# A change to a kernel

A Trainium2 kernel in Tile for eight cores. Each change is traced through the code before it is run; then its result is given, and at the end why.

## The inputs

From the reference program:

~~~python
D_MODEL = 1024
BATCH = 1
SEQ = 128
DEPTH = 1
DEC_BATCH = 1
DEC_SEQ = 512
PAST_LEN = 128
GRID_W = 64
N_HEADS = 8
QK_NOPE = 64
QK_ROPE = 32
V_HEAD = 64
Q_LORA = 256
KV_LORA = 128
ROPE_AXIS = QK_ROPE // 2
ROPE_BASE = 10000.0
ATTN_SCALE = (QK_NOPE + QK_ROPE) ** -0.5
Q_BLOCK = 128
D_CONV = D_MODEL
CONV_W = 3
N_GROUPS = 4
EXP_PER_GROUP = 8
N_EXPERTS = N_GROUPS * EXP_PER_GROUP
TOP_K = 2
D_EXPERT = 256
EPS = 1e-6
IN_COLS = 3 * D_CONV + Q_LORA + KV_LORA + QK_ROPE + 2 * D_MODEL
kernel_name = "hybrid_dit_conv_mla_hmoe_step"
_drawn_inputs = setup_float32
def setup_float32(seed: int = 0) -> dict:
    key = jax.random.key(0)
    ks = jax.random.split(key, 32)
    f32 = jnp.float32
    def nrm(k, shape, scale):
        return jax.random.normal(k, shape, f32) * scale
    def gain(k, shape):
        return 1.0 + 0.05 * jax.random.normal(k, shape, f32)
    L = DEPTH
    return {
        'x_prompt': nrm(ks[0], (BATCH, SEQ, D_MODEL), 1.0),
        'x_sample': nrm(ks[1], (DEC_BATCH, DEC_SEQ, D_MODEL), 1.0),
        'cache_ckv': nrm(ks[2], (DEC_BATCH, DEPTH, PAST_LEN, KV_LORA), 1.0),
        'cache_krope': nrm(ks[3], (DEC_BATCH, DEPTH, PAST_LEN, QK_ROPE), 1.0),
        'c': nrm(ks[4], (DEC_BATCH, D_MODEL), 1.0),
        'c_ctx': nrm(ks[5], (D_MODEL,), 1.0),
        'norm1': gain(ks[6], (L, D_MODEL)),
        'w_ada': nrm(ks[7], (L, D_MODEL, 6 * D_MODEL), D_MODEL ** -0.5),
        'b_ada': nrm(ks[8], (L, 6 * D_MODEL), 0.02),
        'w_in': nrm(ks[9], (L, D_MODEL, IN_COLS), D_MODEL ** -0.5),
        'conv_w': nrm(ks[10], (L, CONV_W, D_CONV), CONV_W ** -0.5),
        'w_conv_out': nrm(ks[11], (L, D_CONV, D_MODEL), D_CONV ** -0.5),
        'q_norm': gain(ks[12], (L, Q_LORA)),
        'w_uq': nrm(ks[13], (L, Q_LORA, N_HEADS * (QK_NOPE + QK_ROPE)), Q_LORA ** -0.5),
        'kv_norm': gain(ks[14], (L, KV_LORA)),
        'w_ukv': nrm(ks[15], (L, KV_LORA, N_HEADS * (QK_NOPE + V_HEAD)), KV_LORA ** -0.5),
        'w_o': nrm(ks[16], (L, N_HEADS * V_HEAD, D_MODEL), (N_HEADS * V_HEAD) ** -0.5),
        'w_mix_out': nrm(ks[17], (L, D_MODEL, D_MODEL), D_MODEL ** -0.5),
        'norm2': gain(ks[18], (L, D_MODEL)),
        'w_grp': nrm(ks[19], (L, D_MODEL, N_GROUPS), D_MODEL ** -0.5),
        'w_exp': nrm(ks[20], (L, D_MODEL, N_EXPERTS), D_MODEL ** -0.5),
        'w_up': nrm(ks[21], (L, N_EXPERTS, D_MODEL, D_EXPERT), D_MODEL ** -0.5),
        'w_gate': nrm(ks[22], (L, N_EXPERTS, D_MODEL, D_EXPERT), D_MODEL ** -0.5),
        'w_down': nrm(ks[23], (L, N_EXPERTS, D_EXPERT, D_MODEL), D_EXPERT ** -0.5),
        'final_norm': gain(ks[24], (D_MODEL,)),
    }
def setup_float32(seed=0):
    import zlib
    import numpy as np
    out = dict(_drawn_inputs(seed))
    spreads = {}
    factors = {'cache_ckv': 3.464, 'cache_krope': 5.759, 'q_norm': 8.0}
    for name, (base, spread) in spreads.items():
        noise = np.random.default_rng([zlib.crc32(name.encode()), seed]).standard_normal(out[name].shape)
        drawn = base * np.exp(spread * noise) if base else spread * noise
        out[name] = __import__('jax').numpy.asarray(drawn.astype(out[name].dtype))
    for name, factor in factors.items():
        out[name] = (out[name] * factor).astype(out[name].dtype)
    return out
def setup_inputs():
    return {k: jnp.asarray(v).astype(jnp.bfloat16) for k, v in setup_float32(0).items()}
~~~

## The kernel

This version passes the check below. Parts that the changes do not touch are left out, as marked.

~~~python
import numpy as np
from concourse import mybir
import concourse.bass as bass
from concourse.kernels.custom_comms.mesh import tile_mesh_einops_device
from concourse.masks import make_identity
BF = mybir.dt.bfloat16
F32 = mybir.dt.float32
ACT = mybir.ActivationFunctionType
ALU = mybir.AluOpType
AX = mybir.AxisListType
G8 = [list(range(8))]
MESH = ("core_a", "core_b", "hbm")
EPS = 1e-6
SCALE = 96.0 ** -0.5
def input_shard_spec():
    return {
        "w_conv_out": (None, None, MESH),
        "w_o": (None, None, MESH),
        "w_uq": (None, None, MESH),
        "w_ukv": (None, None, MESH),
    }
def _tables():
# ... lines 23 to 46 left out
def kernel(tc, ins, outs):
    nc = tc.nc
    I32, U32, F16 = mybir.dt.int32, mybir.dt.uint32, mybir.dt.float16
    t_own, t_q, t_moe = _tables()
    d_own = nc.inline_tensor(t_own, name="rope_own")
    d_q = nc.inline_tensor(t_q, name="rope_q")
    d_moe = nc.inline_tensor(t_moe, name="moe_const")
    hd = nc.dram_tensor("h2_rows", [80, 8, 1024], BF)
    yd = nc.dram_tensor("y_rows", [640, 1024], BF)
    V, A, P = nc.vector, nc.scalar, nc.gpsimd
    class T:
        @staticmethod
        def matmul(*a, **kw):
            return tc.keep_in_program_order(nc.tensor.matmul(*a, **kw))
        @staticmethod
        def transpose(*a, **kw):
            return tc.keep_in_program_order(nc.tensor.transpose(*a, **kw))
    def mesh(out, in_, **kw):
        tile_mesh_einops_device(tc, out, in_, replica_groups=G8, **kw)
    with tc.sbuf_pool(name="sb", bufs=1) as sb, tc.psum_pool(name="ps", bufs=1) as pp:
        def S(shape, dt=BF, name=None, **kw):
            return sb.tile(shape, dt, name=name, **kw)
        def PB(name, dt=F32):
            return pp.tile([128, 1024], dt, name=name, tag="b2", bufs=3)
        def PS(name, dt=F32):
            return pp.tile([128, 512], dt, name=name, tag="b1", bufs=2)
        hist = []
        pin = tc.keep_in_program_order
        def behind(ins, prev):
            tc.add_manual_dep(ins.ins, prev.ins.name, mybir.DependencyInfo(mybir.DependencyClass.NoSync, mybir.DependencyReason.DATA), reason="issue order")
            return ins
        gate = [None]
        def load(dst, src, depth=3):
            d = nc.sync.dma_start(dst, src)
            if gate[0] is not None:
                tc.add_manual_dep(d.ins, gate[0].ins.name, mybir.DependencyInfo(mybir.DependencyClass.Sync, mybir.DependencyReason.DATA), reason="behind an exchange")
                gate[0] = None
            if len(hist) >= depth:
                tc.add_manual_dep(d.ins, hist[-depth].ins.name, mybir.DependencyInfo(mybir.DependencyClass.Sync, mybir.DependencyReason.DATA), reason="pace")
            hist.append(d)
            return d
        cr = S([16, 128], name="cr")
# ... lines 89 to 102 left out
        A.activation(tdum[:], mh[:], ACT.Tanh)
        def warm(n, big=False):
            pw = PB("pw") if big else PS("pw")
            for i in range(n):
                T.matmul(pw[:, 0:128], lhsT=ones[:], rhs=ones[:], start=True, stop=True)
        wa1 = S([128, 8, 256], name="wa1", tag="X9")
# ... lines 109 to 125 left out
        mc = S([128, 160], F32, name="mc")
        nc.sync.dma_start(mc[:], d_moe[:, :])
        wl = S([128, 8, 448], name="wl", tag="X6")
        for i in range(2):
            load(wl[:, 4 * i:4 * i + 4, 0:416], win[:, 4 * i:4 * i + 4, 3072:3488], 4)
        wcv = S([128, 3, 8, 128], name="wcv", tag="X7")
        for i in (1, 2, 0):
            for hf in range(2):
                load(wcv[:, i, 4 * hf:4 * hf + 4], win[:, 4 * hf:4 * hf + 4, bass.ds(pid * 128 + i * 1024, 128)])
        def rsqrt(y, ms):
            return P.tensor_tensor(y, ms, mh[0:y.shape[0], 0:y.shape[1]], ALU.pow)
        warm(28)
        pc = PS("pc", BF)
        T.transpose(pc[:, 0:16], cr[:], idb[0:16, 0:16])
        th = S([128, 16], F32, name="th")
        A.activation(th[:], pc[:, 0:16], ACT.Tanh, scale=0.5)
        sc32 = S([128, 16], F32, name="sc32")
        V.scalar_tensor_tensor(sc32[:], th[:], 1.0, pc[:, 0:16], ALU.add, ALU.mult)
        scT = S([128, 8, 4], name="scT")
        scv = sc32[:].rearrange("p (c k) -> p c k", c=2)
        schi = scT[:, :, 0:2].rearrange("p k c -> p c k")
        V.tensor_scalar(schi, scv, 0.5, None, ALU.mult)
        V.scalar_tensor_tensor(scT[:, :, 2:4].rearrange("p k c -> p c k"), scv, 0.5, schi, ALU.mult, ALU.subtract)
        def modpart(w, nm, tag, **kw):
            ps = PS(tag)
            for m in range(nm):
                for k in range(8):
                    T.matmul(ps[:, 4 * m:4 * m + 4], lhsT=w[:, k, m * 128:(m + 1) * 128], rhs=scT[:, k, :], start=(k == 0), stop=(k == 7))
            snd = S([128, nm * 4], F32, name=tag + "s")
            V.tensor_copy(snd[:], ps[:, 0:nm * 4])
            rcv = S([128, 8, nm * 4], F32, name=tag + "r")
            mesh(rcv[:], snd[:], repeat="R p f -> S p R f", **kw)
            return rcv
        def modsum(rcv, n, bias, name, prev=None):
            t = S([128, n, 2], F32, name=name)
            r4 = rcv[:].rearrange("p r (j c) -> p (r j) c", c=4)
            ins = V.tensor_tensor(t[:], r4[:, :, 0:2], r4[:, :, 2:4], ALU.add)
            if prev is not None:
                behind(ins, prev)
            V.tensor_tensor(t[:], t[:], bias.unsqueeze(2).broadcast_to([128, n, 2]), ALU.add)
            return t
        junk = S([128, 512], F32, name="junk")
        so = S([80, 2], F32, name="so")
        A.activation(junk[0:80, :], xo[:, 0:512], ACT.Square, scale=1.0 / 32, accum_out=so[:, 0:1])
        junk2 = S([80, 512], name="junk2", tag="tz")
        V.scalar_tensor_tensor(junk2[:], xo[:, 512:1024], 1.0 / 1024, xo[:, 512:1024], ALU.mult, ALU.mult, accum_out=so[:, 1:2])
        ro = S([80, 2], F32, name="ro")
        V.scalar_tensor_tensor(so[:, 0:1], so[:, 0:1], EPS, so[:, 1:2], ALU.add, ALU.add)
        rsqrt(ro[:, 0:1], so[:, 0:1])
        xon = S([80, 1024], F32, name="xon", tag="txon")
        A.activation(xon[:, 0:512], xo[:, 0:512], ACT.Copy, scale=ro[:, 0:1])
        V.tensor_scalar(xon[:, 512:1024], xo[:, 512:1024], ro[:, 0:1], None, ALU.mult)
        m1 = modpart(wa1, 2, "m1")
        pv = PS("pv", BF)
        T.transpose(pv[:, 0:128], vr[:], idb[:])
        vT = S([128, 128], F32, name="vT")
        V.tensor_copy(vT[:], pv[:, 0:128])
        pxo = PB("pxo")
        for k in range(8):
# ... lines 185 to 189 left out
        V.scalar_tensor_tensor(a1[:], mod1[:, 8:16, :], 1.0, vT[:, 48:56].unsqueeze(2).broadcast_to([128, 8, 2]), ALU.add, ALU.mult)
        def pyv(ps):
            return ps[:].rearrange("p (b f) -> p b f", b=2)[:, :, 0:320].rearrange("p b (k t) -> p b k t", k=4)
        hoT = S([128, 8, 80], name="hoT")
# ... lines 194 to 225 left out
        for i, src in enumerate((hoT, hoL)):
            for k in range(8):
                T.matmul(pl[0:80, 0:448], lhsT=src[:, k, :], rhs=wl[:, k, :], start=(i + k == 0), stop=(i + k == 8))
        sl = S([80, 2], F32, name="sl")
        A.activation(junk[0:80, 0:256], pl[0:80, 0:256], ACT.Square, scale=1.0 / 16, accum_out=sl[:, 0:1])
        A.activation(junk[0:80, 256:384], pl[0:80, 256:384], ACT.Square, scale=128.0 ** -0.5, accum_out=sl[:, 1:2])
        rl = S([80, 2], F32, name="rl")
        V.tensor_scalar(sl[:], sl[:], EPS, None, ALU.add)
        rl_i = rsqrt(rl[:], sl[:])
        lat = S([80, 512], F32, name="lat", tag="tlat")
        P.memset(lat[:, 384:448], 0.0)
        V.tensor_scalar(lat[:, 0:256], pl[0:80, 0:256], rl[:, 0:1], None, ALU.mult)
        V.tensor_scalar(lat[:, 256:384], pl[0:80, 256:384], rl[:, 1:2], None, ALU.mult)
        kt1 = S([80, 32], F32, name="kt1")
        kt2 = S([80, 32], F32, name="kt2")
# ... lines 241 to 251 left out
        gate[0] = V.tensor_tensor(latT[:], plt[:, 0:320].rearrange("p (b t) -> p b t", b=4), lgain[:].unsqueeze(2).broadcast_to([128, 4, 80]), ALU.mult)
# ... lines 253 to 273 left out
        def load_expert(g):
            for i, nm in enumerate(("w_gate", "w_up")):
                src = ins[nm][0, bass.ds(pid + g * 8, 1)].rearrange("o (k p) f -> (o p) k f", p=128)
                for hf in range(2):
                    load(wgu[:, g, i, 4 * hf:4 * hf + 4], src[:, 4 * hf:4 * hf + 4])
            src = ins["w_down"][0, bass.ds(pid + g * 8, 1)].rearrange("o (k p) d -> (o p) k d", p=128)
            for f in range(2):
                load(wdn[:, g, f], src[:, f])
# ... lines 282 to 286 left out
        warm(12)
        def proj(w, name, ps=None, ks=range(8)):
            ps = PB(name) if ps is None else ps
            for k in ks:
                T.matmul(ps[:, 0:512], lhsT=w[:, k, :], rhs=hT[:, :, k, 16:80], start=(k == 0), stop=(k == 7))
                T.matmul(ps[:, 512:640], lhsT=w[:, k, :], rhs=hT[:, :, k, 0:16], start=(k == 0), stop=(k == 7))
            return ps
        LO, HI = range(4), range(4, 8)
# ... lines 295 to 298 left out
        U = S([128, 644], F32, name="U", tag="f1")
# ... lines 300 to 302 left out
        V.tensor_tensor(U[:, 515:643], pu[:, 512:640], cg[:, 512:640], ALU.mult)
        qsw = wuq[:, :, 96:128].rearrange("p k (a h j) -> p k a h j", a=2, h=2)
        qrw = wuq[:, :, 64:96].rearrange("p k (a h j) -> p k a h j", a=2, h=2)
        for a in range(2):
            behind(P.tensor_scalar(qsw[:, :, a, 0, :], qrw[:, :, a, 1, :], -1.0, None, ALU.mult), rl_i)
            behind(P.tensor_copy(qsw[:, :, a, 1, :], qrw[:, :, a, 0, :]), rl_i)
        pct = PS("pct", BF)
        for b in range(2):
            T.transpose(pct[:, b * 128:(b + 1) * 128], cch[:, b * 128:(b + 1) * 128], idb[:])
# ... lines 312 to 336 left out
        oT = S([64, 640], name="oT")
        st = {}
        def s0(j):
            nk, k0 = (640, 0) if j < 4 else (128, 640)
            qs = slice(j * 128, (j + 1) * 128)
            pS = PB("pS")
            T.matmul(pS[:, 0:min(nk, 512)], lhsT=qa[:, qs], rhs=ka[:, k0:k0 + min(nk, 512)], start=True, stop=True)
            if nk > 512:
                T.matmul(pS[:, 512:640], lhsT=qa[:, qs], rhs=ka[:, 512:640], start=True, stop=True)
            mx = S([128, 4], F32, name="mx%d" % j)
            st["r", j] = V.tensor_reduce(mx[:, 0:1], pS[:, 0:nk], AX.X, ALU.max)
            V.tensor_scalar(mx[:, 1:2], mx[:, 0:1], -SCALE, None, ALU.mult)
            pn = S([128, 640], name="pn", tag="pn", bufs=2)
            A.activation(pn[:, 0:nk], pS[:, 0:nk], ACT.Exp, scale=SCALE, bias=mx[:, 1:2], accum_out=mx[:, 2:3])
            V.reciprocal(mx[:, 3:4], mx[:, 2:3])
            st[j] = (nk, k0, mx, pn)
        def s1(j):
            nk, k0, mx, pn = st[j]
            pt = pp.tile([128, 1024], BF, name="pt", tag="b1", bufs=2)
            for b in range(nk // 128):
                T.transpose(pt[:, b * 128:(b + 1) * 128], pn[:, b * 128:(b + 1) * 128], idb[:])
            pT = S([128, 640], name="pT", tag="pT", bufs=2)
            if j % 2:
                A.activation(pT[:, 0:nk], pt[:, 0:nk], ACT.Copy)
            else:
                V.tensor_copy(pT[:, 0:nk], pt[:, 0:nk])
            st[j] = (nk, k0, mx, pT)
        def s2(j):
            nk, k0, mx, pT = st[j]
            po = PS("po")
            for b in range(nk // 128):
                T.matmul(po[:, 0:64], lhsT=pT[:, b * 128:(b + 1) * 128], rhs=va[:, k0 // 128 + b, :], start=(b == 0), stop=(b == nk // 128 - 1))
            on = S([128, 64], name="on", tag="on", bufs=2)
            V.tensor_scalar(on[:], po[:, 0:64], mx[:, 3:4], None, ALU.mult)
            st[j] = on
        def s3(j):
            pot = PS("pot", BF)
            T.transpose(pot[0:64, 0:128], st[j][:], idb[:])
            st["o"] = V.tensor_copy(oT[:, j * 128:(j + 1) * 128], pot[0:64, 0:128])
        def z_out(pbg):
            z = S([128, 640], name="z", tag="tz")
            V.tensor_tensor(z[:, 0:512], pbg[:, 0:512], cv[:, 1:513], ALU.mult)
            V.tensor_tensor(z[:, 512:640], pbg[:, 512:640], cv[:, 515:643], ALU.mult)
            za = S([128, 8, 640], name="za", tag="X1")
            mesh(za[:], z[:], repeat="R p f -> S p R f")
            return za
        tg = S([128, 2, 640], F32, name="tg", tag="X7")
        def gate_out(i, ps):
            A.activation(tg[:, i, :], ps[:, 0:640], ACT.Tanh, scale=0.5)
        cv = S([128, 644], F32, name="cv", tag="f2")
        cs = S([128, 2, 642], F32, name="cs", tag="X6")
        A.activation(cv[:, 1:643], U[:, 1:643], ACT.Copy, scale=vT[:, 76:77])
        for i in range(2):
            A.activation(cs[:, i], U[:, 2 * i:642 + 2 * i], ACT.Copy, scale=vT[:, 75 + 2 * i:76 + 2 * i])
            P.tensor_tensor(cv[:, 1:643], cv[:, 1:643], cs[:, i], ALU.add)
        pf = {}
        def fill(w, name, q):
            if q == 0:
                pf[name] = PB(name)
            proj(w, name, pf[name], range(2 * q, 2 * q + 2))
        def fb(q):
            fill(wcv[:, 0], "pbg", q)
        def fg(i, q):
            fill(wg[:, i], "pg%d" % i, q)
            if q == 3:
                gate_out(i, pf["pg%d" % i])
        s0(0)
        s0(1)
        fb(0)
        fb(1)
        s1(0)
        s0(2)
# ... lines 409 to 427 left out
        s3(2)
        m2 = modpart(wa2, 4, "m2", stream="side")
        s2(4)
        s3(3)
        fg(1, 0)
        s3(4)
        oa = S([64, 8, 640], name="oa", tag="X3")
        mesh(oa[:], oT[:], repeat="R p f -> S p R f")
        mod2 = modsum(m2, 32, vT[:, 16:48], "mod2", st["o"])
        a2 = S([128, 8, 2], F32, name="a2")
        V.scalar_tensor_tensor(a2[:], mod2[:, 16:24, :], 1.0, vT[:, 56:64].unsqueeze(2).broadcast_to([128, 8, 2]), ALU.add, ALU.mult)
        def expand(src, mul, name):
            t = S([128, 8, 80], F32, name=name)
            for c, lo, hi in ((1, 0, 16), (0, 16, 80)):
                A.activation(t[:, :, lo:hi], src[:, :, c:c + 1].broadcast_to([128, 8, hi - lo]), ACT.Copy, scale=mul)
            return t
        g1e = expand(mod2[:, 0:8, :], 0.5, "g1e")
        s2e = expand(mod2[:, 8:16, :], 1.0, "s2e")
        a2e = expand(a2[:], 1.0, "a2e")
# ... lines 447 to 454 left out
        V.scalar_tensor_tensor(yc[:], tg[:, 0, :], 1.0, pyc[:, 0:640], ALU.add, ALU.mult)
        def natural(src, dst, nm):
            pn_ = PB(nm)
            for k in range(8):
                T.transpose(pn_[0:80, k * 128:(k + 1) * 128], src[:, k, :], idf[:])
            A.activation(dst, pn_[0:80, :], ACT.Copy)
# ... lines 461 to 479 left out
        s2n = S([80, 1024], F32, name="s2n", tag="X8")
# ... lines 481 to 486 left out
        V.tensor_copy(swr[:], psw[0:80, 0:36])
        natural(s2e, s2n[:], "pg2")
        ckp = S([128, 2, 128], name="ckp")
        for b in range(2):
            P.tensor_copy(ckp[:, b, :].rearrange("p (r t) -> p r t", r=8), la[:, :, 2 + b, 0:16])
        pck = PS("pck", BF)
        for b in range(2):
            T.transpose(pck[:, b * 128:(b + 1) * 128], ckp[:, b, :], idb[:])
        cko = S([128, 256], name="cko")
        V.tensor_copy(cko[:], pck[:, 0:256])
        nc.sync.dma_start(outs[2][0, 0], cko[:, 0:128])
        nc.sync.dma_start(outs[3][0, 0], cko[:, 192:224])
        x2 = S([128, 8, 80], F32, name="x2", tag="X9")
        tb = S([128, 8, 80], name="tb")
        sq = S([128, 8, 80], name="sq")
        t2 = S([128, 8, 80], F32, name="t2", tag="f2")
        for b in range(2):
            bs = slice(4 * b, 4 * b + 4)
            py = PS("py")
            for j in range(4):
                for k in range(8):
                    T.matmul(py[:, j * 80:j * 80 + 80], lhsT=wmx[:, k, (4 * b + j) * 128:(4 * b + j + 1) * 128], rhs=ma[:, k, :], start=(k == 0), stop=(k == 7))
            V.tensor_tensor(x2[:, bs, :], py[:, 0:320].rearrange("p (k t) -> p k t", k=4), g1e[:, bs, :], ALU.mult)
            V.tensor_tensor(x2[:, bs], x2[:, bs], xoT[:, bs], ALU.add)
            x2_i = A.activation(sq[:, bs], x2[:, bs], ACT.Square, scale=1.0 / 32)
        for b in range(2):
            bs = slice(4 * b, 4 * b + 4)
            pin(V.tensor_tensor(t2[:, bs], x2[:, bs], a2e[:, bs], ALU.mult))
            behind(A.activation(tb[:, bs], t2[:, bs], ACT.Copy), x2_i)
        pr = PS("pr")
        for k in range(8):
            T.matmul(pr[0:80, 0:1], lhsT=sq[:, k, :], rhs=ones[:, 0:1], start=(k == 0), stop=(k == 7))
        plg = PS("plg")
        for k in range(8):
            T.matmul(plg[0:80, 0:36], lhsT=tb[:, k, :], rhs=wr[:, k, :], start=(k == 0), stop=(k == 7))
        pt2 = PB("pt2")
        for k in range(8):
            T.transpose(pt2[0:80, k * 128:(k + 1) * 128], t2[:, k, :], idf[:])
        r2 = S([80, 2], F32, name="r2")
# ... lines 526 to 533 left out
        ml = S([80, 32], F32, name="ml")
        V.tensor_tensor(ml[:].rearrange("p (g e) -> p g e", g=4), lg[:, 4:36].rearrange("p (g e) -> p g e", g=4), gmk[:].unsqueeze(2).broadcast_to([80, 4, 8]), ALU.add)
        t8 = S([80, 8], F32, name="t8")
        V.max(t8[:], ml[:])
        msend = S([80, 8, 4], F32, name="msend")
        V.tensor_scalar(msend[:].rearrange("p e g -> p g e"), ml[:].rearrange("p (g e) -> p g e", g=4), t8[:, 1:2], None, ALU.is_ge)
        CA = S([80, 12, 4], F32, name="CA")
        P.memset(CA[:, 0:4], 0.0)
        mk = CA[:, 4:12]
        mesh(mk, msend[:], rearrange="R p S f -> S p R f", stream="side")
        hn = S([80, 1024], name="hn", tag="X6")
        for b in range(2):
            bs = slice(512 * b, 512 * b + 512)
            gate[0] = pin(V.scalar_tensor_tensor(hn[:, bs], pt2[0:80, bs], r2[:, 1:2], s2n[:, bs], ALU.mult, ALU.add))
        mesh(hd[:, :, :], hn[:], repeat="R p f -> S p R f")
        load_expert(3)
        ngm = S([80, 1], F32, name="ngm")
        V.tensor_scalar(ngm[:], gm[:], -1.0, None, ALU.mult)
        ge = S([80, 4], F32, name="ge")
        gs = S([80, 1], F32, name="gs")
        A.activation(ge[:], lg[:, 0:4], ACT.Exp, bias=ngm[:], accum_out=gs[:])
        dl = S([80, 1], F32, name="dl")
        V.tensor_tensor(dl[:], t8[:, 0:1], t8[:, 1:2], ALU.subtract)
        w1 = S([80, 1], F32, name="w1")
        A.activation(w1[:], dl[:], ACT.Tanh, scale=0.5)
        pgi = S([80, 1], F32, name="pgi")
        wgt2 = S([80, 2], F32, name="wgt2")
        i8 = S([80, 8], U32, name="i8")
        i8f = S([80, 2], F32, name="i8f")
        c1 = S([80, 2, 32], F32, name="c1")
        wsum = S([80, 8], F32, name="wsum")
        dg = S([80, 8, 80], name="dg")
        def combine_weights():
            pin(V.reciprocal(pgi[:], gs[:]))
            pin(V.max_index(i8[:], t8[:], ml[:]))
            V.tensor_copy(i8f[:], i8[:, 0:2])
            V.tensor_scalar(w1[:], w1[:], 0.5, 0.5, ALU.mult, ALU.add)
            V.tensor_scalar(wgt2[:, 0:1], w1[:], pgi[:], None, ALU.mult)
            V.tensor_tensor(wgt2[:, 1:2], pgi[:], wgt2[:, 0:1], ALU.subtract)
            for j in range(2):
                V.tensor_scalar(c1[:, j], mc[0:80, 112:144], i8f[:, j:j + 1], wgt2[:, j:j + 1], ALU.is_equal, ALU.mult)
            V.tensor_reduce(wsum[:], c1[:].rearrange("p j (g e) -> p e (j g)", g=4), AX.X, ALU.add)
            for r in range(8):
                V.tensor_scalar(dg[:, r, :], idb[0:80, 0:80], wsum[:, r:r + 1], None, ALU.mult)
        x2n = S([80, 1024], F32, name="x2n", tag="X5")
        fge = S([128, 8, 80], F32, name="fge", tag="f4")
        V.tensor_copy(fge[:], vT[:, 64:72].unsqueeze(2).broadcast_to([128, 8, 80]))
        natural(g2e, gfn[:, 0], "pg2")
        natural(fge, gfn[:, 1], "pfg")
        natural(x2, x2n[:], "px2")
        CB = S([80, 12, 4], F32, name="CB")
        CC = S([80, 12, 4], F32, name="CC")
        P.memset(CB[:, 0:4], 0.0)
        P.memset(CC[:, 0:4], 0.0)
        iot = S([80, 640], F16, name="iot")
        P.iota(iot[:], [[1, 640]], base=1, channel_multiplier=0, allow_small_or_imprecise_dtypes=True)
        idw = S([80, 8, 2], F16, name="idw")
        P.tensor_copy(idw[:], mc[0:80, 80:96].rearrange("p (c r) -> p r c", c=2))
        tot = S([80, 4], F32, name="tot")
        V.tensor_reduce(tot[:], mk.rearrange("p r g -> p g r"), AX.X, ALU.add)
        ppos = PS("ppos")
        T.matmul(ppos[0:80, 0:4], lhsT=mc[0:80, 0:80], rhs=tot[:], start=True, stop=True)
        T.matmul(ppos[:, 4:8], lhsT=onf[:], rhs=tot[:], start=True, stop=True)
        V.tensor_tensor(CB[:, 4:12], CA[:, 4:12], CA[:, 3:11], ALU.add)
        V.tensor_tensor(CC[:, 4:12], CB[:, 4:12], CB[:, 2:10], ALU.add)
        V.tensor_tensor(CB[:, 4:12], CC[:, 4:12], CC[:, 0:8], ALU.add)
        qs1 = S([80, 8, 4], F32, name="qs1")
        V.tensor_tensor(qs1[:], CB[:, 3:11], ppos[0:80, 0:4].unsqueeze(1).broadcast_to([80, 8, 4]), ALU.add)
        qs = S([80, 5, 8], F32, name="qs")
        V.scalar_tensor_tensor(qs[:, 0:4].rearrange("p g r -> p r g"), qs1[:], 1.0, mk, ALU.add, ALU.mult)
        oh = S([80, 5, 8, 128], F16, name="oh", tag="X3")
        hg = S([128, 5, 1024], name="hg", tag="X2")
        hy = S([128, 2, 4, 1024], name="hy", tag="X4")
        hgT, ysc = hy[:, 0], hy[:, 1]
        scats = []
        hrows = hd[:, :, :].rearrange("p r f -> (p r) f")
        ppid = PS("ppid")
        def index(c, j, q, ps):
            V.tensor_tensor(oh[:, c], iot[:, j * 128:(j + 1) * 128].unsqueeze(1).broadcast_to([80, 8, 128]), q.unsqueeze(2).broadcast_to([80, 8, 128]), ALU.is_equal)
            for r in range(8):
                T.matmul(ps, lhsT=oh[:, c, r, :], rhs=idw[:, r, :], start=(r == 0), stop=(r == 7))
            nm = "%d_%d" % (c, j)
            ix = S([128, 2], U32, name="ix" + nm)
            V.tensor_tensor(ix[:], ps[:, 0:2], mc[:, 96:98], ALU.add)
            gat = P.indirect_dma_start(hg[:, c, :], None, hrows, bass.IndirectOffsetOnAxis(ap=ix[:, 0:1], axis=0), bounds_check=639, oob_is_err=False)
            return ix, gat
        def a1_rows(c):
            b = c % 4
            pt = pp.tile([128, 1024], BF, name="pt", tag="b1", bufs=2)
            for k in range(8):
                T.transpose(pt[:, k * 128:(k + 1) * 128], hg[:, c, k * 128:(k + 1) * 128], idb[:])
            V.tensor_copy(hgT[:, b, 0:512], pt[:, 0:512])
            A.activation(hgT[:, b, 512:1024], pt[:, 512:1024], ACT.Copy)
        def a2_up(c, wgu_k):
            b = c % 4
            pgu = PB("pgu")
            for k in range(8):
                T.matmul(pgu[:, 0:512], lhsT=hgT[:, b, k * 128:(k + 1) * 128], rhs=wgu_k(k), start=(k == 0), stop=(k == 7))
            eth = S([128, 256], F32, name="eth", tag="eth", bufs=2)
            A.activation(eth[:], pgu[:, 0:256], ACT.Tanh, scale=0.5)
            V.scalar_tensor_tensor(eth[:], eth[:], 1.0, pgu[:, 0:256], ALU.add, ALU.mult)
            ea = S([128, 256], name="ea", tag="ea", bufs=2)
            V.scalar_tensor_tensor(ea[:], eth[:], 0.5, pgu[:, 256:512], ALU.mult, ALU.mult)
            return ea
        def b1_mid(ea):
            pa = PS("pa", BF)
            for f in range(2):
                T.transpose(pa[:, f * 128:(f + 1) * 128], ea[:, f * 128:(f + 1) * 128], idb[:])
            eT = S([128, 256], name="eT", tag="eT", bufs=2)
            V.tensor_copy(eT[:], pa[:, 0:256])
            return eT
        def b2_down(c, eT, ix, wdn_f, last):
            b = c % 4
            for hf in range(2):
                py_ = PB("py_")
                for f in range(2):
                    T.matmul(py_[:, 0:512], lhsT=eT[:, f * 128:(f + 1) * 128], rhs=wdn_f(f, hf), start=(f == 0), stop=(f == 1))
                if hf == 0:
                    A.activation(ysc[:, b, 0:512], py_[:, 0:512], ACT.Copy)
                else:
                    V.tensor_copy(ysc[:, b, 512:1024], py_[:, 0:512])
            sc = P.indirect_dma_start(yd[:, :], bass.IndirectOffsetOnAxis(ap=ix[:, 1:2], axis=0), ysc[:, b, :], None, bounds_check=639, oob_is_err=False)
            if not last:
                for o in scats:
                    tc.declare_no_dep(sc.ins, o.ins, reason="disjoint rows")
                scats.append(sc)
        def wg_of(g):
            return lambda k: wgu[:, g, :, k, :]
        def wd_of(g):
            return lambda f, hf: wdn[:, g, f, hf * 512:(hf + 1) * 512]
        wg_fl = lambda k: wgu[:, bass.ds(fexp, 1), :, k, :].rearrange("p o c f -> p (o c) f")
        wd_fl = lambda f, hf: wdn[:, bass.ds(fexp, 1), f, hf * 512:(hf + 1) * 512].rearrange("p o d -> p (o d)")
        idx = [index(0, 0, qs[:, 0], ppid[:, 0:2])]
        warm(24, True)
        idx.append(index(1, 0, qs[:, 1], ppid[:, 4:6]))
        warm(24, True)
        fl = S([128, 5, 4], F32, name="fl")
        fs = S([128, 4], F32, name="fs")
        V.tensor_tensor(fl[:, 0], ppos[:, 4:8], mc[:, 102:106], ALU.add)
        V.tensor_reduce(fs[:, 0:1], fl[:, 0], AX.X, ALU.max)
        V.tensor_scalar(fl[:, 1], fl[:, 0], fs[:, 0:1], None, ALU.is_equal)
        xi = S([1, 2], I32, name="xi")
        V.tensor_tensor(fl[:, 2], fl[:, 1], mc[:, 106:110], ALU.mult)
        V.tensor_reduce(fs[:, 1:2], fl[:, 2], AX.X, ALU.add)
        V.tensor_copy(xi[:, 0:1], fs[0:1, 1:2])
        idx.append(index(2, 0, qs[:, 2], ppid[:, 8:10]))
        a1_rows(0)
        idx.append(index(3, 0, qs[:, 3], ppid[:, 12:14]))
        eas, eTs = {}, {}
        eas[0] = a2_up(0, wg_of(0))
        a1_rows(1)
        V.tensor_tensor(qs1[:], qs[:, 0:4].rearrange("p g r -> p r g"), fl[0:80, 1].unsqueeze(1).broadcast_to([80, 8, 4]), ALU.mult)
        V.tensor_reduce(qs[:, 4].unsqueeze(2), qs1[:], AX.X, ALU.add)
        idx.append(index(4, 1, qs[:, 4], ppid[:, 16:18]))
        fexp = None
        for c in range(1, 6):
            if c == 4:
                fexp = nc.tensor.value_load(xi[0:1, 0:1], min_val=0, max_val=3)
            if c < 5:
                eas[c] = a2_up(c, wg_of(c) if c < 4 else wg_fl)
            eTs[c - 1] = b1_mid(eas[c - 1])
            if c < 4:
                a1_rows(c + 1)
            b2_down(c - 1, eTs[c - 1], idx[c - 1][0], wd_of(c - 1) if c < 5 else wd_fl, False)
            if c == 1:
                combine_weights()
        V.scalar_tensor_tensor(fl[:, 3], fl[:, 1], -128.0, ppos[:, 4:8], ALU.mult, ALU.add)
        V.tensor_scalar(fl[:, 4], fl[:, 3], 128.5, None, ALU.is_gt)
        for j in (2, 3, 4):
            V.scalar_tensor_tensor(fl[:, 4], fl[:, 3], 128.0 * j + 0.5, fl[:, 4], ALU.is_gt, ALU.add)
        V.tensor_tensor(fl[:, 2], fl[:, 4], mc[:, 98:102], ALU.mult)
        V.tensor_reduce(fs[:, 2:3], fl[:, 2], AX.X, ALU.add)
        V.tensor_copy(xi[:, 1:2], fs[0:1, 2:3])
        qo = S([80, 4, 8], F32, name="qo")
        V.scalar_tensor_tensor(qo[:], fl[0:80, 1].unsqueeze(2).broadcast_to([80, 4, 8]), -128.0, qs[:, 0:4], ALU.mult, ALU.add)
        code = nc.values_load(xi[0:1, 1:2], min_val=0, max_val=4096)
        with tc.If(code > 0):
            for g in range(4):
                for j in range(1, 5):
                    with tc.If((code // (8 ** g)) % 8 >= j):
                        ppx = PS("ppx")
                        ix, _ = index(g, j, qo[:, g], ppx[:, 0:2])
                        a1_rows(g)
                        b2_down(g, b1_mid(a2_up(g, wg_of(g))), ix, wd_of(g), True)
        y8 = S([80, 8, 1024], name="y8", tag="X4")
        mesh(y8[:], yd[:, :].rearrange("(p s) f -> p s f", s=8), rearrange="R p S f -> S p R f")
        warm(36, True)
        x3 = S([80, 1024], F32, name="x3", tag="txon")
        s3 = S([80, 8], F32, name="s3")
# ... lines 723 to 746 left out
~~~

## The check

Each version is built for the chip and then run in the instruction-level simulator with its race detector on. The run must end, and the outputs must be finite and agree with the reference within bounds. A version can fail by a data race, a semaphore race, a deadlock, NaN or inf, wrong values, a read of memory that it has not written, or a refusal by the build. The simulator fills memory that was never written with NaN and refuses most reads of bytes that still belong to an earlier tile. Tile gives a tile its slot at its first write; tiles of one tag take their slots in the order in which the code first writes them, while other ready work may be reordered; a deadlock over slots is found when the kernel is built.

## Change 1, to the kernel above

~~~diff
--- before.py
+++ after.py
@@ -53,14 +53,21 @@
     d_moe = nc.inline_tensor(t_moe, name="moe_const")
     hd = nc.dram_tensor("h2_rows", [80, 8, 1024], BF)
     yd = nc.dram_tensor("y_rows", [640, 1024], BF)
-    V, A, P = nc.vector, nc.scalar, nc.gpsimd
-    class T:
-        @staticmethod
-        def matmul(*a, **kw):
-            return tc.keep_in_program_order(nc.tensor.matmul(*a, **kw))
-        @staticmethod
-        def transpose(*a, **kw):
-            return tc.keep_in_program_order(nc.tensor.transpose(*a, **kw))
+    class InOrder:
+        def __init__(self, engine):
+            self.engine, self.last = engine, None
+        def __getattr__(self, name):
+            fn = getattr(self.engine, name)
+            def call(*a, **kw):
+                one = fn(*a, **kw)
+                if InOrder.on:
+                    if self.last is not None:
+                        tc.add_manual_dep(one.ins, self.last.ins.name, mybir.DependencyInfo(mybir.DependencyClass.NoSync, mybir.DependencyReason.DATA), reason="program order")
+                    self.last = one
+                return one
+            return call
+    InOrder.on = True
+    V, A, P, T = (InOrder(e) for e in (nc.vector, nc.scalar, nc.gpsimd, nc.tensor))
     def mesh(out, in_, **kw):
         tile_mesh_einops_device(tc, out, in_, replica_groups=G8, **kw)
     with tc.sbuf_pool(name="sb", bufs=1) as sb, tc.psum_pool(name="ps", bufs=1) as pp:
@@ -71,10 +78,6 @@
         def PS(name, dt=F32):
             return pp.tile([128, 512], dt, name=name, tag="b1", bufs=2)
         hist = []
-        pin = tc.keep_in_program_order
-        def behind(ins, prev):
-            tc.add_manual_dep(ins.ins, prev.ins.name, mybir.DependencyInfo(mybir.DependencyClass.NoSync, mybir.DependencyReason.DATA), reason="issue order")
-            return ins
         gate = [None]
         def load(dst, src, depth=3):
             d = nc.sync.dma_start(dst, src)
@@ -134,6 +137,22 @@
                 load(wcv[:, i, 4 * hf:4 * hf + 4], win[:, 4 * hf:4 * hf + 4, bass.ds(pid * 128 + i * 1024, 128)])
         def rsqrt(y, ms):
             return P.tensor_tensor(y, ms, mh[0:y.shape[0], 0:y.shape[1]], ALU.pow)
+        def modpart(w, nm, tag, **kw):
+            ps = PS(tag)
+            for m in range(nm):
+                for k in range(8):
+                    T.matmul(ps[:, 4 * m:4 * m + 4], lhsT=w[:, k, m * 128:(m + 1) * 128], rhs=scT[:, k, :], start=(k == 0), stop=(k == 7))
+            snd = S([128, nm * 4], F32, name=tag + "s")
+            V.tensor_copy(snd[:], ps[:, 0:nm * 4])
+            rcv = S([128, 8, nm * 4], F32, name=tag + "r")
+            mesh(rcv[:], snd[:], repeat="R p f -> S p R f", **kw)
+            return rcv
+        def modsum(rcv, n, bias, name):
+            t = S([128, n, 2], F32, name=name)
+            r4 = rcv[:].rearrange("p r (j c) -> p (r j) c", c=4)
+            V.tensor_tensor(t[:], r4[:, :, 0:2], r4[:, :, 2:4], ALU.add)
+            V.tensor_tensor(t[:], t[:], bias.unsqueeze(2).broadcast_to([128, n, 2]), ALU.add)
+            return t
         warm(28)
         pc = PS("pc", BF)
         T.transpose(pc[:, 0:16], cr[:], idb[0:16, 0:16])
@@ -146,24 +165,6 @@
         schi = scT[:, :, 0:2].rearrange("p k c -> p c k")
         V.tensor_scalar(schi, scv, 0.5, None, ALU.mult)
         V.scalar_tensor_tensor(scT[:, :, 2:4].rearrange("p k c -> p c k"), scv, 0.5, schi, ALU.mult, ALU.subtract)
-        def modpart(w, nm, tag, **kw):
-            ps = PS(tag)
-            for m in range(nm):
-                for k in range(8):
-                    T.matmul(ps[:, 4 * m:4 * m + 4], lhsT=w[:, k, m * 128:(m + 1) * 128], rhs=scT[:, k, :], start=(k == 0), stop=(k == 7))
-            snd = S([128, nm * 4], F32, name=tag + "s")
-            V.tensor_copy(snd[:], ps[:, 0:nm * 4])
-            rcv = S([128, 8, nm * 4], F32, name=tag + "r")
-            mesh(rcv[:], snd[:], repeat="R p f -> S p R f", **kw)
-            return rcv
-        def modsum(rcv, n, bias, name, prev=None):
-            t = S([128, n, 2], F32, name=name)
-            r4 = rcv[:].rearrange("p r (j c) -> p (r j) c", c=4)
-            ins = V.tensor_tensor(t[:], r4[:, :, 0:2], r4[:, :, 2:4], ALU.add)
-            if prev is not None:
-                behind(ins, prev)
-            V.tensor_tensor(t[:], t[:], bias.unsqueeze(2).broadcast_to([128, n, 2]), ALU.add)
-            return t
         junk = S([128, 512], F32, name="junk")
         so = S([80, 2], F32, name="so")
         A.activation(junk[0:80, :], xo[:, 0:512], ACT.Square, scale=1.0 / 32, accum_out=so[:, 0:1])
@@ -172,10 +173,10 @@
         ro = S([80, 2], F32, name="ro")
         V.scalar_tensor_tensor(so[:, 0:1], so[:, 0:1], EPS, so[:, 1:2], ALU.add, ALU.add)
         rsqrt(ro[:, 0:1], so[:, 0:1])
+        m1 = modpart(wa1, 2, "m1")
         xon = S([80, 1024], F32, name="xon", tag="txon")
         A.activation(xon[:, 0:512], xo[:, 0:512], ACT.Copy, scale=ro[:, 0:1])
         V.tensor_scalar(xon[:, 512:1024], xo[:, 512:1024], ro[:, 0:1], None, ALU.mult)
-        m1 = modpart(wa1, 2, "m1")
         pv = PS("pv", BF)
         T.transpose(pv[:, 0:128], vr[:], idb[:])
         vT = S([128, 128], F32, name="vT")
@@ -231,7 +232,7 @@
         A.activation(junk[0:80, 256:384], pl[0:80, 256:384], ACT.Square, scale=128.0 ** -0.5, accum_out=sl[:, 1:2])
         rl = S([80, 2], F32, name="rl")
         V.tensor_scalar(sl[:], sl[:], EPS, None, ALU.add)
-        rl_i = rsqrt(rl[:], sl[:])
+        rsqrt(rl[:], sl[:])
         lat = S([80, 512], F32, name="lat", tag="tlat")
         P.memset(lat[:, 384:448], 0.0)
         V.tensor_scalar(lat[:, 0:256], pl[0:80, 0:256], rl[:, 0:1], None, ALU.mult)
@@ -304,8 +305,8 @@
         qsw = wuq[:, :, 96:128].rearrange("p k (a h j) -> p k a h j", a=2, h=2)
         qrw = wuq[:, :, 64:96].rearrange("p k (a h j) -> p k a h j", a=2, h=2)
         for a in range(2):
-            behind(P.tensor_scalar(qsw[:, :, a, 0, :], qrw[:, :, a, 1, :], -1.0, None, ALU.mult), rl_i)
-            behind(P.tensor_copy(qsw[:, :, a, 1, :], qrw[:, :, a, 0, :]), rl_i)
+            P.tensor_scalar(qsw[:, :, a, 0, :], qrw[:, :, a, 1, :], -1.0, None, ALU.mult)
+            P.tensor_copy(qsw[:, :, a, 1, :], qrw[:, :, a, 0, :])
         pct = PS("pct", BF)
         for b in range(2):
             T.transpose(pct[:, b * 128:(b + 1) * 128], cch[:, b * 128:(b + 1) * 128], idb[:])
@@ -344,7 +345,7 @@
             if nk > 512:
                 T.matmul(pS[:, 512:640], lhsT=qa[:, qs], rhs=ka[:, 512:640], start=True, stop=True)
             mx = S([128, 4], F32, name="mx%d" % j)
-            st["r", j] = V.tensor_reduce(mx[:, 0:1], pS[:, 0:nk], AX.X, ALU.max)
+            V.tensor_reduce(mx[:, 0:1], pS[:, 0:nk], AX.X, ALU.max)
             V.tensor_scalar(mx[:, 1:2], mx[:, 0:1], -SCALE, None, ALU.mult)
             pn = S([128, 640], name="pn", tag="pn", bufs=2)
             A.activation(pn[:, 0:nk], pS[:, 0:nk], ACT.Exp, scale=SCALE, bias=mx[:, 1:2], accum_out=mx[:, 2:3])
@@ -372,7 +373,7 @@
         def s3(j):
             pot = PS("pot", BF)
             T.transpose(pot[0:64, 0:128], st[j][:], idb[:])
-            st["o"] = V.tensor_copy(oT[:, j * 128:(j + 1) * 128], pot[0:64, 0:128])
+            V.tensor_copy(oT[:, j * 128:(j + 1) * 128], pot[0:64, 0:128])
         def z_out(pbg):
             z = S([128, 640], name="z", tag="tz")
             V.tensor_tensor(z[:, 0:512], pbg[:, 0:512], cv[:, 1:513], ALU.mult)
@@ -383,12 +384,6 @@
         tg = S([128, 2, 640], F32, name="tg", tag="X7")
         def gate_out(i, ps):
             A.activation(tg[:, i, :], ps[:, 0:640], ACT.Tanh, scale=0.5)
-        cv = S([128, 644], F32, name="cv", tag="f2")
-        cs = S([128, 2, 642], F32, name="cs", tag="X6")
-        A.activation(cv[:, 1:643], U[:, 1:643], ACT.Copy, scale=vT[:, 76:77])
-        for i in range(2):
-            A.activation(cs[:, i], U[:, 2 * i:642 + 2 * i], ACT.Copy, scale=vT[:, 75 + 2 * i:76 + 2 * i])
-            P.tensor_tensor(cv[:, 1:643], cv[:, 1:643], cs[:, i], ALU.add)
         pf = {}
         def fill(w, name, q):
             if q == 0:
@@ -400,8 +395,20 @@
             fill(wg[:, i], "pg%d" % i, q)
             if q == 3:
                 gate_out(i, pf["pg%d" % i])
+        cv = S([128, 644], F32, name="cv", tag="f2")
+        cs = S([128, 2, 642], F32, name="cs", tag="X6")
+        def conv_tap(i):
+            if i == 1:
+                A.activation(cv[:, 1:643], U[:, 1:643], ACT.Copy, scale=vT[:, 76:77])
+                return
+            c = cs[:, i // 2]
+            A.activation(c, U[:, i:642 + i], ACT.Copy, scale=vT[:, 75 + i:76 + i])
+            P.tensor_tensor(cv[:, 1:643], cv[:, 1:643], c, ALU.add)
         s0(0)
+        conv_tap(1)
         s0(1)
+        conv_tap(0)
+        conv_tap(2)
         fb(0)
         fb(1)
         s1(0)
@@ -433,7 +440,7 @@
         s3(4)
         oa = S([64, 8, 640], name="oa", tag="X3")
         mesh(oa[:], oT[:], repeat="R p f -> S p R f")
-        mod2 = modsum(m2, 32, vT[:, 16:48], "mod2", st["o"])
+        mod2 = modsum(m2, 32, vT[:, 16:48], "mod2")
         a2 = S([128, 8, 2], F32, name="a2")
         V.scalar_tensor_tensor(a2[:], mod2[:, 16:24, :], 1.0, vT[:, 56:64].unsqueeze(2).broadcast_to([128, 8, 2]), ALU.add, ALU.mult)
         def expand(src, mul, name):
@@ -489,6 +496,8 @@
         ckp = S([128, 2, 128], name="ckp")
         for b in range(2):
             P.tensor_copy(ckp[:, b, :].rearrange("p (r t) -> p r t", r=8), la[:, :, 2 + b, 0:16])
+        fge = S([128, 8, 80], F32, name="fge", tag="X5")
+        P.tensor_copy(fge[:], vT[:, 64:72].unsqueeze(2).broadcast_to([128, 8, 80]))
         pck = PS("pck", BF)
         for b in range(2):
             T.transpose(pck[:, b * 128:(b + 1) * 128], ckp[:, b, :], idb[:])
@@ -508,11 +517,11 @@
                     T.matmul(py[:, j * 80:j * 80 + 80], lhsT=wmx[:, k, (4 * b + j) * 128:(4 * b + j + 1) * 128], rhs=ma[:, k, :], start=(k == 0), stop=(k == 7))
             V.tensor_tensor(x2[:, bs, :], py[:, 0:320].rearrange("p (k t) -> p k t", k=4), g1e[:, bs, :], ALU.mult)
             V.tensor_tensor(x2[:, bs], x2[:, bs], xoT[:, bs], ALU.add)
-            x2_i = A.activation(sq[:, bs], x2[:, bs], ACT.Square, scale=1.0 / 32)
+            A.activation(sq[:, bs], x2[:, bs], ACT.Square, scale=1.0 / 32)
         for b in range(2):
             bs = slice(4 * b, 4 * b + 4)
-            pin(V.tensor_tensor(t2[:, bs], x2[:, bs], a2e[:, bs], ALU.mult))
-            behind(A.activation(tb[:, bs], t2[:, bs], ACT.Copy), x2_i)
+            (V.tensor_tensor(t2[:, bs], x2[:, bs], a2e[:, bs], ALU.mult))
+            A.activation(tb[:, bs], t2[:, bs], ACT.Copy)
         pr = PS("pr")
         for k in range(8):
             T.matmul(pr[0:80, 0:1], lhsT=sq[:, k, :], rhs=ones[:, 0:1], start=(k == 0), stop=(k == 7))
@@ -544,7 +553,7 @@
         hn = S([80, 1024], name="hn", tag="X6")
         for b in range(2):
             bs = slice(512 * b, 512 * b + 512)
-            gate[0] = pin(V.scalar_tensor_tensor(hn[:, bs], pt2[0:80, bs], r2[:, 1:2], s2n[:, bs], ALU.mult, ALU.add))
+            gate[0] = (V.scalar_tensor_tensor(hn[:, bs], pt2[0:80, bs], r2[:, 1:2], s2n[:, bs], ALU.mult, ALU.add))
         mesh(hd[:, :, :], hn[:], repeat="R p f -> S p R f")
         load_expert(3)
         ngm = S([80, 1], F32, name="ngm")
@@ -564,8 +573,8 @@
         wsum = S([80, 8], F32, name="wsum")
         dg = S([80, 8, 80], name="dg")
         def combine_weights():
-            pin(V.reciprocal(pgi[:], gs[:]))
-            pin(V.max_index(i8[:], t8[:], ml[:]))
+            (V.reciprocal(pgi[:], gs[:]))
+            (V.max_index(i8[:], t8[:], ml[:]))
             V.tensor_copy(i8f[:], i8[:, 0:2])
             V.tensor_scalar(w1[:], w1[:], 0.5, 0.5, ALU.mult, ALU.add)
             V.tensor_scalar(wgt2[:, 0:1], w1[:], pgi[:], None, ALU.mult)
@@ -576,8 +585,6 @@
             for r in range(8):
                 V.tensor_scalar(dg[:, r, :], idb[0:80, 0:80], wsum[:, r:r + 1], None, ALU.mult)
         x2n = S([80, 1024], F32, name="x2n", tag="X5")
-        fge = S([128, 8, 80], F32, name="fge", tag="f4")
-        V.tensor_copy(fge[:], vT[:, 64:72].unsqueeze(2).broadcast_to([128, 8, 80]))
         natural(g2e, gfn[:, 0], "pg2")
         natural(fge, gfn[:, 1], "pfg")
         natural(x2, x2n[:], "px2")
@@ -594,6 +601,7 @@
         ppos = PS("ppos")
         T.matmul(ppos[0:80, 0:4], lhsT=mc[0:80, 0:80], rhs=tot[:], start=True, stop=True)
         T.matmul(ppos[:, 4:8], lhsT=onf[:], rhs=tot[:], start=True, stop=True)
+        pcnt = S([128, 4], F32, name="pcnt")
         V.tensor_tensor(CB[:, 4:12], CA[:, 4:12], CA[:, 3:11], ALU.add)
         V.tensor_tensor(CC[:, 4:12], CB[:, 4:12], CB[:, 2:10], ALU.add)
         V.tensor_tensor(CB[:, 4:12], CC[:, 4:12], CC[:, 0:8], ALU.add)
@@ -607,9 +615,9 @@
         hgT, ysc = hy[:, 0], hy[:, 1]
         scats = []
         hrows = hd[:, :, :].rearrange("p r f -> (p r) f")
-        ppid = PS("ppid")
-        def index(c, j, q, ps):
+        def index(c, j, q):
             V.tensor_tensor(oh[:, c], iot[:, j * 128:(j + 1) * 128].unsqueeze(1).broadcast_to([80, 8, 128]), q.unsqueeze(2).broadcast_to([80, 8, 128]), ALU.is_equal)
+            ps = PS("ppid")[:, 0:2]
             for r in range(8):
                 T.matmul(ps, lhsT=oh[:, c, r, :], rhs=idw[:, r, :], start=(r == 0), stop=(r == 7))
             nm = "%d_%d" % (c, j)
@@ -652,6 +660,7 @@
                     A.activation(ysc[:, b, 0:512], py_[:, 0:512], ACT.Copy)
                 else:
                     V.tensor_copy(ysc[:, b, 512:1024], py_[:, 0:512])
+            P.last = None
             sc = P.indirect_dma_start(yd[:, :], bass.IndirectOffsetOnAxis(ap=ix[:, 1:2], axis=0), ysc[:, b, :], None, bounds_check=639, oob_is_err=False)
             if not last:
                 for o in scats:
@@ -663,28 +672,29 @@
             return lambda f, hf: wdn[:, g, f, hf * 512:(hf + 1) * 512]
         wg_fl = lambda k: wgu[:, bass.ds(fexp, 1), :, k, :].rearrange("p o c f -> p (o c) f")
         wd_fl = lambda f, hf: wdn[:, bass.ds(fexp, 1), f, hf * 512:(hf + 1) * 512].rearrange("p o d -> p (o d)")
-        idx = [index(0, 0, qs[:, 0], ppid[:, 0:2])]
+        idx = [index(0, 0, qs[:, 0])]
         warm(24, True)
-        idx.append(index(1, 0, qs[:, 1], ppid[:, 4:6]))
+        V.tensor_copy(pcnt[:], ppos[:, 4:8])
+        idx.append(index(1, 0, qs[:, 1]))
         warm(24, True)
         fl = S([128, 5, 4], F32, name="fl")
         fs = S([128, 4], F32, name="fs")
-        V.tensor_tensor(fl[:, 0], ppos[:, 4:8], mc[:, 102:106], ALU.add)
+        V.tensor_tensor(fl[:, 0], pcnt[:], mc[:, 102:106], ALU.add)
         V.tensor_reduce(fs[:, 0:1], fl[:, 0], AX.X, ALU.max)
         V.tensor_scalar(fl[:, 1], fl[:, 0], fs[:, 0:1], None, ALU.is_equal)
         xi = S([1, 2], I32, name="xi")
         V.tensor_tensor(fl[:, 2], fl[:, 1], mc[:, 106:110], ALU.mult)
         V.tensor_reduce(fs[:, 1:2], fl[:, 2], AX.X, ALU.add)
         V.tensor_copy(xi[:, 0:1], fs[0:1, 1:2])
-        idx.append(index(2, 0, qs[:, 2], ppid[:, 8:10]))
+        idx.append(index(2, 0, qs[:, 2]))
         a1_rows(0)
-        idx.append(index(3, 0, qs[:, 3], ppid[:, 12:14]))
+        idx.append(index(3, 0, qs[:, 3]))
         eas, eTs = {}, {}
         eas[0] = a2_up(0, wg_of(0))
         a1_rows(1)
         V.tensor_tensor(qs1[:], qs[:, 0:4].rearrange("p g r -> p r g"), fl[0:80, 1].unsqueeze(1).broadcast_to([80, 8, 4]), ALU.mult)
         V.tensor_reduce(qs[:, 4].unsqueeze(2), qs1[:], AX.X, ALU.add)
-        idx.append(index(4, 1, qs[:, 4], ppid[:, 16:18]))
+        idx.append(index(4, 1, qs[:, 4]))
         fexp = None
         for c in range(1, 6):
             if c == 4:
@@ -697,7 +707,7 @@
             b2_down(c - 1, eTs[c - 1], idx[c - 1][0], wd_of(c - 1) if c < 5 else wd_fl, False)
             if c == 1:
                 combine_weights()
-        V.scalar_tensor_tensor(fl[:, 3], fl[:, 1], -128.0, ppos[:, 4:8], ALU.mult, ALU.add)
+        V.scalar_tensor_tensor(fl[:, 3], fl[:, 1], -128.0, pcnt[:], ALU.mult, ALU.add)
         V.tensor_scalar(fl[:, 4], fl[:, 3], 128.5, None, ALU.is_gt)
         for j in (2, 3, 4):
             V.scalar_tensor_tensor(fl[:, 4], fl[:, 3], 128.0 * j + 0.5, fl[:, 4], ALU.is_gt, ALU.add)
@@ -707,14 +717,16 @@
         qo = S([80, 4, 8], F32, name="qo")
         V.scalar_tensor_tensor(qo[:], fl[0:80, 1].unsqueeze(2).broadcast_to([80, 4, 8]), -128.0, qs[:, 0:4], ALU.mult, ALU.add)
         code = nc.values_load(xi[0:1, 1:2], min_val=0, max_val=4096)
+        InOrder.on = False
         with tc.If(code > 0):
             for g in range(4):
                 for j in range(1, 5):
                     with tc.If((code // (8 ** g)) % 8 >= j):
-                        ppx = PS("ppx")
-                        ix, _ = index(g, j, qo[:, g], ppx[:, 0:2])
+                        ix, _ = index(g, j, qo[:, g])
                         a1_rows(g)
                         b2_down(g, b1_mid(a2_up(g, wg_of(g))), ix, wd_of(g), True)
+        InOrder.on = True
+        V.last = A.last = P.last = T.last = None
         y8 = S([80, 8, 1024], name="y8", tag="X4")
         mesh(y8[:], yd[:, :].rearrange("(p s) f -> p s f", s=8), rearrange="R p S f -> S p R f")
         warm(36, True)
~~~

### Trace

1. Hunks in order.
 - `InOrder` replaces `T`: V, A, P and T become proxies that add a NoSync dependency from each instruction to the previous one made through the same proxy. `pin` and `behind` go.
 - `modpart` and `modsum` move up; `modsum` loses `prev`. `m1 = modpart(wa1, 2, "m1")` moves above `xon` (tag b1).
 - `rl_i`, `x2_i`, `st["r", j]` and `st["o"]` go, with their `behind` calls.
 - The convolution becomes `conv_tap(i)`, interleaved with `s0` (cv f2, cs X6).
 - `fge` moves from V to P, from tag f4 to X5, and up to just after `ckp`.
 - `pcnt` [128,4] F32 is new; `ppos[:, 4:8]` is copied to it.
 - `index` allocates its own `PS("ppid")`; the shared `ppid` and the `ppx` go.
 - `P.last = None` precedes each scatter; `InOrder.on` is False inside the If, and every `last` is cleared after it.

2. Does the proxy work as Python? `engine` and `last` are set in `__init__`, `on` on the class, so `__getattr__` is reached only for engine methods. `P.last = None` writes the instance. `one.ins` is the field the old `behind` used on `tensor_tensor`, `activation` and `tensor_copy` results, and the code uses `sc.ins` on the indirect DMA. `nc.sync` loads, `nc.tensor.value_load` and the instructions inside `mesh` bypass the proxies.

3. Are removed names still read? Each printed use of `pin`, `behind`, `rl_i`, `x2_i` and `st["o"]` is rewritten; `(V.reciprocal(pgi[:], gs[:]))` is a plain call. Omitted lines cannot be searched for them.

4. NoSync gives queue order only. Does any data edge go away? The removed `behind` edges were themselves NoSync with reason "issue order". Data waits come from tile access tracking, which does not depend on them. The Trainium skill's VectorE page warns that the DRAIN does not protect a same-engine read-after-write; those waits were not carried by `pin` or `behind`, so nothing protective is lost.

5. In-order engines can turn a slot wait into a cycle: a first write waits for a reader queued behind it. A test that is enough here is that the last reader of a tile precedes, in the code, the first write `bufs` tiles later. Tag b1 (two slots) in the tail runs ppos, ppid0, ppid1, ppid2, pt0, ppid3, pt1, ppid4, pa0, pt2, pa1, pt3, pa2, pt4, pa3, pa4.
 - ppid1 needs the slot of ppos or of ppid0. Readers of ppos: `qs1`, before index 0, and `V.tensor_copy(pcnt[:], ppos[:, 4:8])`, before index 1. Both precede ppid1's matmuls.
 - ppid2 needs ppos or ppid1 gone: ppos is read before index 1, ppid1 by `ix` inside index 1. pt0 needs ppid1, read in index 1.
 - A middle trip, c=2: pa1 needs ppid4 or pa0 gone and pt3 needs pt2 gone; `b1_mid` copies pa0 to eT and `a1_rows` drains pt2 on V and A, both earlier.
 - Last: pa4 needs pa2's `eT` copy, a trip or more earlier.
 Without `pcnt`, the late read at `fl[:, 3]` would have held ppos behind an ordered V queue. Both late reads now use `pcnt[:]`, written once before either.

6. Tag b2 (three slots) around the attention: pS0, pS1, pbg (`fb(0)`), then pS2 in `s0(2)`. pS2 needs pS0, read by `V.tensor_reduce` and the Exp in `s0(0)`. pbg stays open during this, as before. pn (two slots): the third pn, in `s0(2)`, follows `s1(0)`, which transposes pn0. The remaining schedule (409 to 427) is left out; T was already in program order there, and the new constraint is only on A, V and P.

7. Does the rotation hold for eth, ea and eT? ea0 is written before the loop, ea1 at c=1, then `b1_mid(eas[0])` reads ea0, and ea2 is written at c=2. eT0 is read by `b2_down` at c=1, two writes before eT2. `hgT[:, 0]` is rewritten by `a1_rows(4)` at c=3, after `a2_up(0)`. `ysc[:, 0]` is rewritten at c=5 and waits for scatter 0, which waits for nothing later.

8. Convolution by hand. Old: cv = U[1:643]·vT[76]; then U[0:642]·vT[75] in cs 0 and U[2:644]·vT[77] in cs 1. New: `conv_tap(1)` gives the first; i=0 gives `cs[:, 0]`, `U[:, 0:642]`, vT 75:76; i=2 gives `cs[:, 1]`, `U[:, 2:644]`, vT 77:78. The addition order is the same. On A the queue is Exp0, tap 1, Exp1, taps 0 and 2. U is written by V before `s0`, so no A instruction waits on one behind it. `P.tensor_tensor` takes only SBUF operands.

9. `fge` on P: input vT and output fge are both SBUF F32, so the PSUM prohibition for GPSIMD is not touched. Size 8·80·4 = 2560 B, under x2n's 4096 B in the same tag. Order in X5: fge, then x2n. `natural(fge, gfn[:, 1], "pfg")` reads fge on PE before `natural(x2, x2n[:], "px2")` writes x2n on A, so x2n's wait is on earlier work. Which tile held X5 before fge is not printed. Could fge wait on a later reader? If that reader were a PE matmul such as those on `ma` or `wmx`, it would not need P: between fge and the x2 block the printed inputs come from `ckp` (earlier), T, V and A. The `ckp` copies directly above are already queued. A later P reader of that old tile, or a reader queued behind something that waits for later P work, would close a cycle; the printed later P instructions touch `CA`, `CB`, `CC`, `iot`, `idw`, the gathers and the scatters; lines 526 to 533 and 723 to 746 are left out.

10. The qsw copies on P come after the second `rsqrt` and the `lat` memset in code order, so the old `behind(..., rl_i)` order is still implied. P waiting for the wuq load blocks only later P work.

11. Could mesh waits on ordered V loop back? `modsum` of mod2 waits for m2's exchange, whose send copy `V.tensor_copy(snd[:], ...)` precedes it; the oT copies feeding `oa` precede it too. `tot` waits for `mk`, sent from `msend`, earlier on V. The loads gated by `gate[0]` wait on V instructions that have no later load in their past. The moved `m1` needs scT, wa1 and one b1 slot; pc is already drained by th and sc32.

12. Gathers and scatters. Gather 4 is chained after gather 3. Scatter c has no predecessor by the reset, and `declare_no_dep(sc.ins, o.ins, ...)` thus never meets a manual edge between the same two scatters. After scatter 0 the next proxied P instruction is scatter 1, reset again. Rows read from hd and written to yd are different tensors.

13. Inside the If, T loses program order. Accumulating matmuls write the same columns of `ps`, `pgu` or `py_`, so write-after-write tracking orders each group; each group has its own tile, so no `start=True` reaches another group's bank. The transposes into pt and pa overwrite and never accumulate, as the Trainium skill's PSUM page states. Slots follow the data chain ppid, pt, pgu, pa, py_. Clearing `last` afterwards avoids edges that cross over the block.

14. Accumulation in `index`: one group of eight matmuls per private bank, start at r=0 and stop at r=7; the old version packed five groups at columns 0, 4, 8, 12 and 16 of one bank. The new form is safer with respect to `first_mm` clearing. `ps[:, 0:2]` covers all columns written.

15. Weighing: no certain fault appears. The main residual risk is a slot cycle from fully ordered queues in omitted lines, above all X5's earlier tile. The riskiest new access is the read of ppos under ordered V, and `V.tensor_copy(pcnt[:], ppos[:, 4:8])` before index 1 closes it. The forecast is that the version should pass; a deadlock would be the likeliest failure.

Verdict before the run: it passes the check (chance of passing: 82 in 100).

### Result

The version passed the check.

## Why change 1 passed

A near version deadlocked:

~~~text
concourse.bass_interp.DeadlockException: Deadlock detected!
Tile xfa_2595 (needed by I-2605, InstRemoteDMABroadcastHostgenTriggerAnt from custom_comms/mesh.py::135) is waiting for a slot of tag 'XW' of pool 'sb' (bufs=1); all of that tag's slots are held by wgu_419.
Tile pt_1224 (needed by I-1225, InstMatmult from kernel.py::62) is waiting for a slot of tag 'b1' of pool 'ps' (bufs=2); all of that tag's slots are held by ppid_1122, ppos_1109.
If the tiles on a line above must be live at the same time, raise bufs= for their tag or give some of them another tag.
[cut]
~~~

From that version to this one (the hunks that bear on the fault; 2 others are left out):

~~~diff
--- before.py
+++ after.py
@@ -602,4 +602,5 @@
         T.matmul(ppos[0:80, 0:4], lhsT=mc[0:80, 0:80], rhs=tot[:], start=True, stop=True)
         T.matmul(ppos[:, 4:8], lhsT=onf[:], rhs=tot[:], start=True, stop=True)
+        pcnt = S([128, 4], F32, name="pcnt")
         V.tensor_tensor(CB[:, 4:12], CA[:, 4:12], CA[:, 3:11], ALU.add)
         V.tensor_tensor(CC[:, 4:12], CB[:, 4:12], CB[:, 2:10], ALU.add)
@@ -615,7 +616,7 @@
         scats = []
         hrows = hd[:, :, :].rearrange("p r f -> (p r) f")
-        ppid = PS("ppid")
-        def index(c, j, q, ps):
+        def index(c, j, q):
             V.tensor_tensor(oh[:, c], iot[:, j * 128:(j + 1) * 128].unsqueeze(1).broadcast_to([80, 8, 128]), q.unsqueeze(2).broadcast_to([80, 8, 128]), ALU.is_equal)
+            ps = PS("ppid")[:, 0:2]
             for r in range(8):
                 T.matmul(ps, lhsT=oh[:, c, r, :], rhs=idw[:, r, :], start=(r == 0), stop=(r == 7))
@@ -671,11 +673,12 @@
         wg_fl = lambda k: wgu[:, bass.ds(fexp, 1), :, k, :].rearrange("p o c f -> p (o c) f")
         wd_fl = lambda f, hf: wdn[:, bass.ds(fexp, 1), f, hf * 512:(hf + 1) * 512].rearrange("p o d -> p (o d)")
-        idx = [index(0, 0, qs[:, 0], ppid[:, 0:2])]
+        idx = [index(0, 0, qs[:, 0])]
         warm(24, True)
-        idx.append(index(1, 0, qs[:, 1], ppid[:, 4:6]))
+        V.tensor_copy(pcnt[:], ppos[:, 4:8])
+        idx.append(index(1, 0, qs[:, 1]))
         warm(24, True)
         fl = S([128, 5, 4], F32, name="fl")
         fs = S([128, 4], F32, name="fs")
-        V.tensor_tensor(fl[:, 0], ppos[:, 4:8], mc[:, 102:106], ALU.add)
+        V.tensor_tensor(fl[:, 0], pcnt[:], mc[:, 102:106], ALU.add)
         V.tensor_reduce(fs[:, 0:1], fl[:, 0], AX.X, ALU.max)
         V.tensor_scalar(fl[:, 1], fl[:, 0], fs[:, 0:1], None, ALU.is_equal)
@@ -684,7 +687,7 @@
         V.tensor_reduce(fs[:, 1:2], fl[:, 2], AX.X, ALU.add)
         V.tensor_copy(xi[:, 0:1], fs[0:1, 1:2])
-        idx.append(index(2, 0, qs[:, 2], ppid[:, 8:10]))
+        idx.append(index(2, 0, qs[:, 2]))
         a1_rows(0)
-        idx.append(index(3, 0, qs[:, 3], ppid[:, 12:14]))
+        idx.append(index(3, 0, qs[:, 3]))
         eas, eTs = {}, {}
         eas[0] = a2_up(0, wg_of(0))
@@ -692,5 +695,5 @@
         V.tensor_tensor(qs1[:], qs[:, 0:4].rearrange("p g r -> p r g"), fl[0:80, 1].unsqueeze(1).broadcast_to([80, 8, 4]), ALU.mult)
         V.tensor_reduce(qs[:, 4].unsqueeze(2), qs1[:], AX.X, ALU.add)
-        idx.append(index(4, 1, qs[:, 4], ppid[:, 16:18]))
+        idx.append(index(4, 1, qs[:, 4]))
         fexp = None
         for c in range(1, 6):
@@ -705,5 +708,5 @@
             if c == 1:
                 combine_weights()
-        V.scalar_tensor_tensor(fl[:, 3], fl[:, 1], -128.0, ppos[:, 4:8], ALU.mult, ALU.add)
+        V.scalar_tensor_tensor(fl[:, 3], fl[:, 1], -128.0, pcnt[:], ALU.mult, ALU.add)
         V.tensor_scalar(fl[:, 4], fl[:, 3], 128.5, None, ALU.is_gt)
         for j in (2, 3, 4):
~~~

The place most likely to break was tag `b1`, which has two slots (`bufs=2`). Code-order queues on V and PE turn late accesses to the tiles in both slots into a cycle.

The near version's message names it: `pt_1224`, needed by a matmul-class instruction, waits while `ppid_1122, ppos_1109` hold both slots. There the shared `ppid` was still to be written by the later `index(3)` and `index(4)` calls, and `ppos[:, 4:8]` was still to be read by `fl[:, 3]`. The `pt` of `a1_rows(0)` comes before `index(3)`, `index(4)` and `fl[:, 3]` in the code. With PE in order, `index(3)`'s matmuls sit behind the transpose that wants the slot; V's `fl[:, 3]` sits behind `a1_rows`' copy out of `pt`. Neither slot can be freed.

Here `V.tensor_copy(pcnt[:], ppos[:, 4:8])` ends `ppos` before `index(1)`, and `ps = PS("ppid")[:, 0:2]` gives each call a tile whose last reader is the `ix` add inside that call. The first `pt` then needs only tiles already drained.

The rule, from the check's slot statement and the message, is that a tile's last reader must not queue behind the write that needs its slot. The `XW` line (`xfa_2595`, `wgu_419`) is likely downstream: experts still use `wgu`.

On a chip. No chip run of this version is shown, and a pass in the simulator leaves that open.

The trace in hindsight. Step 5 decided it, listing `b1` in write order and naming the late `ppos` read; it justified `pcnt`, but beyond step 1's list of hunks only step 14 came back to the shared `ppid`, and for accumulation, not for its held slot.

Step 5 has two false pairings. In "pa1 needs ppid4 or pa0 gone" the tile two places before pa1 in its own list is pa0, not ppid4; "pt3 needs pt2 gone" is right. In "pa4 needs pa2's `eT` copy" the tile two places before pa4 is pt4, which `a1_rows(4)` drains at c=3. All of these are drained by earlier reads, so the conclusion stands. Step 5's "Both late reads now use `pcnt[:]`" is right.

Step 12's "the next proxied P instruction is scatter 1" holds in the printed loop.

Steps 3, 6 and 9 rested on left-out lines; the pass settles their doubts for this build.

To carry over. When engines are forced into code order, list each pool tag's tiles in write order and check that every tile's last write and read come before the first write that reuses its slot, tiles shared across calls included.
